# A change to a kernel

A Trainium2 kernel in raw Bass. Each change is traced through the code before it is run; then its result is given, and at the end why.

## The inputs

From the reference program:

~~~python
D_MODEL = 1024
BATCH = 1
SEQ = 256
DEPTH = 2
N_A_LAYERS = DEPTH // 2
N_B_LAYERS = DEPTH - N_A_LAYERS
D_FF = ((8 * D_MODEL // 3) + 127) // 128 * 128
CONV_WIDTH = 31
HEAD_DIM = 128
N_HEADS = D_MODEL // HEAD_DIM
MOBA_BLOCK = 256
MOBA_TOPK = 3
Q_CHUNK = 32
RMS_EPS = 1e-6
LN_EPS = 1e-5
MACARON_WEIGHT = 0.5
NEG_INF = -1e30
GRID_W = 64
NORM_EPS = 1e-6
NA_HEADS = 8
NA_HEAD_DIM = 64
NA_WIDTH = NA_HEADS * NA_HEAD_DIM
NA_KH_MAX = 8
NA_KW = 16
SSD_D_INNER = D_MODEL
SSD_HEAD_DIM = 64
SSD_HEADS = SSD_D_INNER // SSD_HEAD_DIM
SSD_GROUPS = 4
SSD_STATE = 128
SSD_CONV = 4
SSD_CHUNK = 128
SSD_CONV_DIM = SSD_D_INNER + 2 * SSD_GROUPS * SSD_STATE
DT_MIN = 0.001
DT_MAX = 0.1
EVEN_SPLITS = [NA_WIDTH, 2 * NA_WIDTH, 3 * NA_WIDTH,
               3 * NA_WIDTH + SSD_D_INNER,
               3 * NA_WIDTH + SSD_D_INNER + SSD_CONV_DIM]
EVEN_IN_WIDTH = 3 * NA_WIDTH + SSD_D_INNER + SSD_CONV_DIM + 2 * SSD_HEADS
EVEN_MIX_WIDTH = NA_WIDTH + SSD_D_INNER
def setup_inputs(seed=0):
    out = dict(first_inputs(seed))
    for name, value in second_inputs(seed + 1).items():
        if name != "x":
            out[name + "_2"] = value
    return out
def setup_inputs(seed=0):
    import zlib
    import numpy as np
    out = dict(_drawn_inputs(seed))
    spreads = {}
    factors = {'ffn_norm_post': 3.133,
     'kv_norm': 3.862,
     'even_mix_norm_2': 4.556,
     'na_q_norm_2': 8.0,
     'na_k_norm_2': 8.0,
     'na_rel_bias_2': 8.0,
     'ssd_conv_b_2': 8.0,
     'ssd_D_2': 200.0,
     'ssd_out_norm_2': 6.736,
     'odd_mix_norm_2': 8.0,
     'gqa_q_norm_2': 8.0,
     'gqa_k_norm_2': 8.0,
     'ffn_norm_2': 5.234}
    for name, (base, spread) in spreads.items():
        noise = np.random.default_rng([zlib.crc32(name.encode()), seed]).standard_normal(out[name].shape)
        drawn = base * np.exp(spread * noise) if base else spread * noise
        out[name] = __import__('jax').numpy.asarray(drawn.astype(out[name].dtype))
    for name, factor in factors.items():
        out[name] = (out[name] * factor).astype(out[name].dtype)
    return out
~~~

## The kernel

This version passes the check below. Parts that the changes do not touch are left out, as marked.

~~~python
from contextlib import ExitStack
import numpy as np
import concourse.bass as bass
from concourse import mybir
F32 = mybir.dt.float32
F32R = mybir.dt.float32r
ACT = mybir.ActivationFunctionType
ALU = mybir.AluOpType
AX = mybir.AxisListType
D = 1024
FF = 2816
NJ = FF // 256
# ... lines 13 to 17 left out
WINDOW = 160
NF = WINDOW // 2
# ... lines 20 to 25 left out
def _layout(table, items):
    at = 0
    for name, n in items:
        table[name] = (at, n)
# ... lines 30 to 36 stand in the diff
N_DFT = 3 * WINDOW + 256
def fourier():
    w = 2 * np.pi * (np.arange(NF) + 0.5) / WINDOW
    c = np.zeros((128, N_DFT))
    def there(at, pos, rows):
        a = pos[:, None] * w
        c[rows, at:at + WINDOW] = np.concatenate([np.cos(a), -np.sin(a)], axis=1)
    there(DFT["main"], np.arange(128) + TAPS - 1, slice(0, 128))
    there(DFT["tail"], np.arange(TAPS - 1), slice(128 - TAPS + 1, 128))
    there(DFT["taps"], TAPS - 1 - np.arange(TAPS), slice(0, TAPS))
    a = w[:, None] * (np.arange(128) + TAPS - 1)
    c[0:NF, DFT["back"]:] = np.concatenate([np.cos(a), -np.sin(a)], axis=1) * 2 / WINDOW
    return c
def constants():
    c = np.zeros((128, N_CST), np.float32)
    def put(name, v):
        a, n = CST[name]
        c[:, a:a + n] = v.reshape(128, n)
    i = np.arange(128)
    put("ident", np.eye(128))
    put("tf", (i[:, None] <= i[None, :]))
    put("tb", (i[:, None] >= i[None, :]))
    put("ones", np.ones((128, 128)))
    put("uf", (i[:, None] > i[None, :]))
    put("ub", (i[:, None] < i[None, :]))
    put("mf", np.where(i[:, None] <= i[None, :], 0.0, NEG))
    put("mb", np.where(i[:, None] >= i[None, :], 0.0, NEG))
# ... lines 64 to 70 stand in the diff
    kc = np.arange(64)
    inside = (kc[None] >= st[:, None]) & (kc[None] < st[:, None] + 16)
    put("win", np.where(inside, 0.0, NEG))
    t = i[:, None] + 128 * np.arange(2)[None, :]
    freqs = (np.float32(10000.0) ** (-np.arange(0, 32, 2, dtype=np.float32) / np.float32(32))).astype(np.float32)
    ang = np.concatenate([(t // 64).astype(np.float32)[:, :, None] * freqs,
                          (t % 64).astype(np.float32)[:, :, None] * freqs], axis=-1)
    put("cos", np.repeat(np.cos(ang), 2, axis=-1))
    s = np.repeat(np.sin(ang), 2, axis=-1)
    s[:, :, 0::2] *= -1.0
    put("sin", s)
    put("dft", fourier())
    return c
def pack_stream(i):
    out = []
    def cols(w, spans):
        w = np.concatenate([w[:, a:b] for a, b in spans], axis=1)
        v = w.reshape(2, 4, 128, 512).transpose(0, 2, 1, 3).reshape(2, 128, 2048)
        out.extend([v[0], v[1]])
    def rows(w, r0):
# ... lines 91 to 133 left out
    return np.stack([v[n] for n in GAINS])
# ... lines 135 to 189 left out
        self.engine, self.seen = engine, {}
    def wait_ge(self, steps, *step):
        if isinstance(self.engine, Silent):
            return
        n = steps.at[step]
        if self.seen.get(steps, 0) < n:
            self.engine.wait_ge(steps.sem, n)
            self.seen[steps] = n
class Room:
    pass
def spread(ap, at, n):
    dims = [list(d) for d in ap.ap]
    return bass.AP(tensor=ap.tensor, offset=ap.offset, ap=dims[:at] + [[0, n]] + dims[at:])
def build(nc, x_in, w_in, rows_in, small_in, cols_in, bias_in, taps_in, rpb_in, cst_in, out):
    ctx = ExitStack()
    with ctx:
        def sb(name, shape, dt=F32, stack=ctx):
            return stack.enter_context(nc.sbuf_tensor(name, shape, dt))
# ... lines 208 to 211 left out
        ps = ctx.enter_context(nc.psum_tensor("ps", [128, 4096], F32))
        def bank(b, n=1):
            return ps[:, 512 * b:512 * (b + n)]
# ... lines 215 to 223 left out
        xn = sb("xn", [128, 2, D])
        tmp = sb("tmp", [128, D])
        ident = sb("ident", [128, 128])
# ... lines 227 to 280 left out
                cv.ya = sb("ya", [128, 2, D], F32, ph)
# ... lines 282 to 284 left out
        with ExitStack() as ph:
# ... lines 286 to 290 left out
            at.vv = sb("vv", [128, 2, D], F32, ph)
            at.dm = sb("dm", [128, 2, 256], F32, ph)
# ... lines 293 to 295 left out
        with ExitStack() as ph:
            ev = Room()
            with ExitStack() as same:
                ev.zs = sb("zs", [128, 2, D], F32, same)
            ev.oTh = sb("oTh", [128, 4, 2, 128], F32R, ph)
            ev.oTl = sb("oTl", [128, 4, 2, 128], F32R, ph)
            with ExitStack() as same:
# ... lines 303 to 309 stand in the diff
            ev.dz = sb("dz", [128, 8, 64], F32, ph)
            ev.dec = sb("dec", [128, 4, 16], F32, ph)
            ev.dte = sb("dte", [128, 2, 16], F32, ph)
            ev.gqk = sb("gqk", [128, 64], F32, ph)
            with ExitStack() as same:
                ev.nab0 = sb("nabfirst", [128, 2, 512], F32, same)
# ... lines 316 to 322 stand in the diff
            ev.sm = sb("smn", [128, 36], F32, ph)
            with ExitStack() as ph2:
                ev.xp = sb("xp", [128, 4, 260], F32, ph2)
# ... lines 326 to 332 left out
        with ExitStack() as ph:
            od = Room()
            od.qg = sb("qg", [128, 2, D], F32, ph)
# ... lines 336 to 352 left out
        formed = steps("formed")
        scored, valued = steps("scored"), steps("valued")
        squared, act_hi, silu, hT_hi = steps("squared"), steps("act_hi"), steps("silu"), steps("hT_hi")
        kept, exped, copied = steps("kept"), steps("exped"), steps("copied")
        act_lo, hT_lo, scaled, added, product = steps("act_lo"), steps("hT_lo"), steps("scaled"), steps("added"), steps("product")
        peaked, weighed, convolved, roped, made = steps("peaked"), steps("weighed"), steps("convolved"), steps("roped"), steps("made")
# ... lines 359 to 364 left out
        const_in = {n: steps("in_" + n) for n in ("dm", "win", "tri", "mask", "sel", "cs", "dft")}
# ... lines 366 to 381 left out
        def M_of(u, r):
            return ev.xc[:, 4 * (u % 2) + 2 * r:4 * (u % 2) + 2 * r + 2, :].rearrange("p c (u n) -> p (c u) n", u=2)
# ... lines 384 to 424 left out
            def fill(self, most, done):
                while most and self.room(done):
                    self.need(self.next + 1)
                    most -= 1
# ... lines 429 to 432 left out
        def tensor_program(pe, on):
            emptied = {}
# ... lines 435 to 438 left out
            def mm(o, lhs, rhs, start, stop):
                return pe.matmul(o, lhs, rhs, start=start, stop=stop, skip_group_check=False)
# ... lines 441 to 513 left out
            def turn_in(name, t):
                on.wait_ge(ident_in)
                on.wait_ge(scaled, name, t)
                for b in range(2):
                    clear(6 + b)
                    transposes(6 + b, [xn[:, t, 512 * b + 128 * k:512 * b + 128 * k + 128] for k in range(4)]).then_inc(*flipped(name, t, b))
# ... lines 520 to 563 left out
            def spectrum(j):
                n = j - 4
                if 0 <= n < 4:
# ... lines 567 to 569 left out
                    on.wait_ge(made, "dft")
                    on.wait_ge(made, "taps")
                    h, l = (table(p, "taps", NF, NF * part) for p in (cv.dfh, cv.dfl))
                    mm3(bank(b)[0:NF, :], h, l, cv.th[:, u], cv.tl[:, u], True, True).then_inc(*formed("taps", n))
                    emptied[b] = [(copied, "spectra", n)]
            def conv():
# ... lines 576 to 578 left out
                on.wait_ge(made, "dft")
# ... lines 580 to 582 left out
                def forward(j, w):
# ... lines 584 to 592 left out
                    m.then_inc(*formed("window", j, w))
                    emptied[b] = [(product, "crossed", j, w)]
                def back(j, w):
# ... lines 596 to 603 left out
                    m.then_inc(*formed("conv", j, w))
                    if j >= 2 or w:
                        emptied[b] = [(copied, "ya", j, w)]
                def both(j):
# ... lines 608 to 629 left out
                def begin(t, beside=None):
                    for b in range(2):
                        on.wait_ge(kept, "ya", t, b)
                        clear(6 + b)
                        transposes(6 + b, [cv.ya[:, t, 512 * b + 128 * k:512 * b + 128 * k + 128] for k in range(4)]).then_inc(*flipped("convout", t, b))
# ... lines 635 to 739 left out
            def even():
# ... lines 741 to 743 left out
                def group(i, mid=None):
                    project_t("evenmix", p0 + 4 + 2 * i, (xTh, xTl), 4 - 4 * (i % 2), [(copied, "tap", i, n) for n in range(2)], mid)
                def sums():
# ... lines 747 to 761 stand in the diff
                    clear(b, b + 1)
                    for g in range(4):
                        m = mm(bank(b + g // 2)[:, 256 * (g % 2):256 * (g % 2) + 256], ev.xc[:, 8 + g, 128 * t:128 * t + 128],
                               ev.xc[:, 12 + g, :], True, True)
                    m.then_inc(*formed("cb", t))
                    emptied[b] = emptied[b + 1] = [(copied, "cb", t)]
                def qk_part(j, t):
                    project("evenmix", p0 + 12 + 2 * j, t, 6 + t, (made, "qk", j, t))
                def qk_turn(j, t, b):
# ... lines 771 to 773 left out
                    emptied[b] = [(copied, "qk", j, t)]
                def x_turn(b):
                    on.wait_ge(silu, "xc", 5 + 2 * b)
                    for t in range(2):
                        clear(t)
                        transposes(t, [ev.xc[:, 4 * b + k, 128 * t:128 * t + 128] for k in range(4)]).then_inc(*flipped("xs", t, b))
# ... lines 780 to 787 stand in the diff
                    for r in range(2):
                        g = 64 * r + 32 * l
                        mm(bank(2 + r), ev.trir[g:g + 32, 3, :], ev.rows[g:g + 32, 4 * q:4 * q + 4, :], False, False)
                    for r in range(2):
                        g = 64 * r + 32 * l
                        mm(bank(2 + r), ev.trir[g:g + 32, 4, :], spread(ev.selr[g:g + 32, 4 * q:4 * q + 4], 2, 128), False, True).then_inc(*formed("decay", u, r))
                        emptied[2 + r] = [(exped, "decay", u, r)]
                def outputs(u):
                    l, q = u // 4, u % 4
# ... lines 797 to 808 stand in the diff
                def crossing(l):
                    clear(0, 1)
                    on.wait_ge(made, "xe", l)
                    on.wait_ge(copied, "cb", 1)
                    for g in range(4):
                        m = mm(bank(g // 2)[:, 256 * (g % 2):256 * (g % 2) + 256], ev.cb[:, 1 - l, g, 128 * l:128 * l + 128],
                               xe_of(l)[:, 256 * g:256 * g + 256], True, True)
                    m.then_inc(*formed("off", l))
                    emptied[0] = emptied[1] = [(product, "off", l)]
                def v_part(t):
                    project("evenmix", p0 + 16, t, 6 + t, (copied, "vn", t))
                def turn_ssd(l):
                    on.wait_ge(made, "ssd_out", l)
                    b0 = 2 if l else 6
                    for b in range(2):
                        clear(b0 + b)
                        transposes(b0 + b, [xn[:, l, 512 * b + 128 * k:512 * b + 128 * k + 128] for k in range(4)]).then_inc(*flipped("ssd", l, b))
                        emptied[b0 + b] = [(act_lo, "ssd", l, b)]
                def scores(i):
                    clear(6, 7)
                    on.wait_ge(copied, "qk", 1, 1)
                    on.wait_ge(copied, "win")
# ... lines 831 to 857 left out
                def out_ssd(q, t, mid=None):
                    on.wait_ge(act_lo, "ssd", t, 1)
# ... lines 860 to 872 left out
                m.then_inc(*formed("dt"))
# ... lines 874 to 879 left out
                m.then_inc(*formed("dt_turned"))
# ... lines 881 to 1110 left out
        def scalar_program(act, on):
# ... lines 1112 to 1236 left out
            def conv():
# ... lines 1238 to 1248 left out
                def y_hi(j, w):
                    on.wait_ge(made, "y", j, w)
                    if j:
                        on.wait_ge(formed, "conv", j - 1, w)
                    act.activation(cv.yh[:, w, :, :], cv.y[:, w, :, :], ACT.Copy).then_inc(*act_hi("y", j, w))
                def keep(j):
                    on.wait_ge(formed, "conv", j, 1)
                    act.activation(cv.ya[:, :, 256 * j:256 * j + 256], halves(2 + j % 2, 2), ACT.Copy).then_inc(*copied("ya", j, 1))
                def keep_half(j, w):
                    on.wait_ge(formed, "conv", j, w)
                    act.activation(cv.ya[:, w, 256 * j:256 * j + 256], bank(2 + j % 2)[:, 256 * w:256 * w + 256], ACT.Copy).then_inc(*copied("ya", j, w))
# ... lines 1260 to 1327 left out
            def attn():
# ... lines 1329 to 1333 left out
                def heads(what, p, dst, j, b0, n, scale):
                    h = 4 * j + 2 * n
                    on.wait_ge(*(projected, p) if n == 0 else used(p))
                    act.activation(dst[:, h:h + 2, :], halves(b0 + n, 2), ACT.Copy, scale=scale).then_inc(*copied(what, j, n))
                def heads_q(j, b0, n):
                    heads("qT", p0 + 8 + 2 * j, at.qT, j, b0, n, float(128 ** -0.5))
                def scores(i):
                    for t in range(2):
# ... lines 1342 to 1346 left out
                        e.then_inc(*exped("moba", i, t))
# ... lines 1348 to 1408 left out
            def even():
# ... lines 1410 to 1416 left out
                def fixed():
                    on.wait_ge(const_in["tri"])
                    on.wait_ge(const_in["mask"])
                    on.wait_ge(const_in["sel"])
                    act.activation(ev.trir[:, 0, :], ident[:, :], ACT.Copy)
                    act.activation(ev.trir[:, 1:3, :], ev.act[:, 0:2, :], ACT.Copy).then_inc(*copied("masks"))
                    act.activation(ev.trir[:, 3, :], ev.tri[:, 2, :], ACT.Copy)
                    act.activation(ev.selr[:, :], ev.sel[:, 0:16], ACT.Copy, scale=-1.0)
                    on.wait_ge(const_in["win"])
                    act.activation(ev.winr[:, :], ev.win[:, :], ACT.Copy).then_inc(*copied("win"))
# ... lines 1427 to 1443 left out
                def step_exp():
                    on.wait_ge(made, "abs")
                    act.activation(d[2], d[1], ACT.Exp, scale=-1.0).then_inc(*exped("dt"))
                    on.wait_ge(small_in_)
                    act.activation(d[7][:, 0:32], small[:, a0:a0 + 32], ACT.Exp).then_inc(*exped("alog"))
                def step_log():
                    on.wait_ge(made, "one_more")
                    act.activation(d[4], d[3], ACT.Ln).then_inc(*copied("ln"))
# ... lines 1452 to 1460 stand in the diff
                def factors():
                    on.wait_ge(made, "dec")
                    act.activation(ev.dec[:, :, :], ev.dec[:, :, :], ACT.Exp).then_inc(*exped("dec"))
# ... lines 1464 to 1468 left out
                def qk_turn(j, t, b):
                    on.wait_ge(flipped, "qk", j, t)
                    on.wait_ge(convolved, "xp", 3, 1)
                    on.wait_ge(formed, "dt_turned")
                    act.activation((ev.kTn if j else ev.qTn)[:, :, 128 * t:128 * t + 128], halves(b), ACT.Copy).then_inc(*copied("qk", j, t))
                def x_turn(b):
                    for t in range(2):
                        on.wait_ge(flipped, "xs", t, b)
                        on.wait_ge(flipped, "evenmix", t, 1)
                        act.activation(xn[:, t, 512 * b:512 * b + 512], bank(t), ACT.Copy).then_inc(*copied("xs", t, b))
                def decays(u):
                    for r in range(2):
                        on.wait_ge(formed, "decay", u, r)
                        if u >= 2:
                            on.wait_ge(formed, "out", u - 2)
                        else:
                            on.wait_ge(flipped, "xs", 1, u)
                        act.activation(M_of(u, r), halves(2 + r), ACT.Exp).then_inc(*exped("decay", u, r))
# ... lines 1487 to 1489 left out
                def group_squares(l):
# ... lines 1491 to 1494 left out
                    a.then_inc(*squared("ssd", l))
                def turn_ssd(l):
                    for b in range(2):
                        on.wait_ge(flipped, "ssd", l, b)
                        on.wait_ge(multiplied, p0 + 17)
                        act.activation(xTh[:, 4 * b:4 * b + 4, l, :], halves((2 if l else 6) + b), ACT.Copy).then_inc(*act_hi("ssd", l, b))
                def scores(i):
                    P, a = hood_P(i), 12 * (i % 3)
                    for t in range(2):
# ... lines 1504 to 1507 left out
                        e.then_inc(*exped("hood", i, t))
                def turn(i, kk):
                    on.wait_ge(turned, "hood", i, kk)
# ... lines 1511 to 1517 stand in the diff
                    on.wait_ge(valued, "hood", i)
                    on.wait_ge(squared, "ssd", 1)
                    act.activation(ev.oTh[:, i, :, :], bank(5)[:, 0:256].rearrange("p (t n) -> p t n", t=2), ACT.Copy).then_inc(*act_hi("ohood", i))
# ... lines 1521 to 1534 left out
                on.wait_ge(formed, "dt")
# ... lines 1536 to 1546 left out
                gate(1, 0)
                ring.need(p0 + 10)
                ring.fill(1, p0 + 8)
# ... lines 1550 to 1557 stand in the diff
                ring.fill(1, p0 + 10)
                gate(2, 1)
                take(3, 0)
                sums()
# ... lines 1562 to 1568 stand in the diff
                gate(3, 1)
                qk_stat(0, 0)
                state_products(1)
# ... lines 1572 to 1632 left out
            def odd():
# ... lines 1634 to 1653 left out
                def scores(i):
                    for hh in range(2):
# ... lines 1656 to 1662 left out
                        e.then_inc(*exped("gqa", i, hh))
# ... lines 1664 to 1740 left out
        def vector_program(dve, on):
            TT, TS, STT = dve.tensor_tensor, dve.tensor_scalar, dve.scalar_tensor_tensor
            begun = []
            def split_half(p, n):
                u, step = slice(1024 * n, 1024 * n + 1024), (p,) if n else (p, "half")
                on.wait_ge(hi, *step)
                TT(wl[:, p, u], raw[:, p, u], wh[:, p, u].bitcast(F32), ALU.subtract).then_inc(*lo(*step))
                begun.append((p, n))
            def split(p):
# ... lines 1750 to 1755 left out
                TT(wl[:, p % RAW, :], raw[:, p % RAW, :], wh[:, p % RING, :].bitcast(F32), ALU.subtract).then_inc(*lo(p))
# ... lines 1757 to 1800 left out
            def tables(j):
# ... lines 1802 to 1807 left out
                if i < 8:
                    row, both = bias_row_of(i), cv.bhl[0:2, 512 * i:512 * i + 512]
# ... lines 1810 to 1879 left out
            def conv():
# ... lines 1881 to 1904 left out
                def y_lo(j, w):
                    on.wait_ge(act_hi, "y", j, w)
                    TT(cv.yl[:, w, :, :], cv.y[:, w, :, :], cv.yh[:, w, :, :].bitcast(F32), ALU.subtract).then_inc(*act_lo("y", j, w))
                def moments(j, ts=(0, 1)):
                    for t in ts:
                        on.wait_ge(copied, "ya", j, t if j >= 2 else 1)
                        bs = stat(("bn", t), 24)
                        dve.bn_stats(bs[:, 6 * j:6 * j + 6], cv.ya[:, t, 256 * j:256 * j + 256]).then_inc(*made("bn", t, j))
# ... lines 1913 to 1915 left out
                def normal(t):
                    on.wait_ge(made, "mv", t)
                    on.wait_ge(rstd, "ln", t)
                    for b in range(2):
                        u = cv.ya[:, t, 512 * b:512 * b + 512]
                        TS(u, u, stat(("mv", t), 2)[:, 0:1], stat(("r", "ln", t)), ALU.subtract, ALU.mult).then_inc(*kept("ya", t, b))
                def begin(t, b):
# ... lines 1923 to 1925 left out
                    TT(xTl[:, v, t, :], u, xTh[:, v, t, :].bitcast(F32), ALU.subtract).then_inc(*act_lo("convout", t, b))
# ... lines 1927 to 1992 left out
            def attn():
                p0 = FIRST["attn"]
                r = rooms["attn"]
                def scores(i):
                    on.wait_ge(scored, "moba", i)
                    on.wait_ge(const_in["dm"])
                    if i >= 3:
                        on.wait_ge(turned, "moba", i - 3, 1)
                    for t in range(2):
# ... lines 2002 to 2006 left out
                        v.then_inc(*weighed("moba", i, t))
                        on.wait_ge(weighed, "moba", i, t)
                        dve.tensor_reduce(r.sm[:, a:a + 2], P, AX.X, ALU.max, negate=True).then_inc(*peaked("moba", i, t))
                def scale(i):
                    for t in range(2):
                        a = 12 * (i % 3) + 6 * t
                        P = r.sc[:, i % 3, t, :, 0:128 * (t + 1)]
                        on.wait_ge(exped, "moba", i, t)
# ... lines 2015 to 2019 left out
                def values(i):
                    on.wait_ge(act_hi, "omoba", i)
                    d = slice(2 * i, 2 * i + 2)
                    TT(xTl[:, d, :, :], bank(moba_out(i)).rearrange("p (h t n) -> p h t n", h=2, t=2), xTh[:, d, :, :].bitcast(F32), ALU.subtract).then_inc(*act_lo("omoba", i))
# ... lines 2024 to 2062 left out
            def head_sum(dst, n, *name):
                on.wait_ge(squared, *name)
                dve.tensor_reduce(stat(("ss", *name), n), dst, AX.X, ALU.add).then_inc(*peaked(*name))
            def head_scale(dst, src, n, *name):
                on.wait_ge(rstd, *name)
                TT(dst, src.rearrange("p (h d) -> p h d", d=64), spread(stat(("r", *name), n), 2, 64), ALU.mult).then_inc(*made(*name))
            def even():
# ... lines 2070 to 2072 left out
                d3 = [ev.dz[:, i, :].rearrange("p (t n) -> p t n", t=2) for i in range(8)]
                cw0 = COLS["cw"][0]
                a2 = ev.act[:, 1, :]
                def heads(ap):
                    return ap.rearrange("p (h d) -> p h d", d=64)
# ... lines 2078 to 2087 left out
                def steps_begin():
                    on.wait_ge(formed, "dt_turned")
                    on.wait_ge(small_in_)
                    db = small[:, SMALL["dtb"][0]:SMALL["dtb"][0] + 32]
                    TT(d3[0], bank(3)[:, 0:64].rearrange("p (t n) -> p t n", t=2), spread(db, 1, 2), ALU.add).then_inc(*made("dt"))
                    on.wait_ge(made, "dt")
                    STT(d[1], d[0], -1.0, d[0], ALU.mult, ALU.max).then_inc(*made("abs"))
                def steps_middle():
                    on.wait_ge(exped, "dt")
                    TS(d[3], d[2], 1.0, None, ALU.add).then_inc(*made("one_more"))
                    on.wait_ge(made, "one_more")
                    STT(d[5], d[3], -1.0, d[2], ALU.add, ALU.subtract).then_inc(*made("off"))
# ... lines 2100 to 2102 left out
                def steps_end():
                    on.wait_ge(made, "off_by")
                    on.wait_ge(copied, "ln")
                    TT(d[4], d[4], d[5], ALU.subtract).then_inc(*made("log"))
# ... lines 2107 to 2130 stand in the diff
                def qk_sum(j, t):
                    head_sum(heads(ev.qn[:, t, :]), 8, "qk", j, t)
                def qk_scale(j, t):
                    dst = heads(ev.qn[:, t, :])
                    on.wait_ge(rstd, "qk", j, t)
                    v = TT(dst, heads(bank(6 + t)), spread(stat(("r", "qk", j, t), 8), 2, 64), ALU.mult)
                    v.then_inc(*made("qk", j, t))
                    if j == 0:
                        on.wait_ge(made, "gqk")
                        on.wait_ge(made, "qk", j, t)
                        TT(dst, dst, spread(ev.gqk[:, :], 1, 8), ALU.mult).then_inc(*made("qkg", j, t))
                def factors():
                    on.wait_ge(exped, "dec")
                    TT(ev.dte[:, 1, :], d3[0][:, 0, 0:16], ev.dec[:, 2, :], ALU.mult)
                    TT(ev.dte[:, 0, :], d3[0][:, 1, 16:32], ev.dec[:, 3, :], ALU.mult).then_inc(*made("dte"))
                def entering(l):
# ... lines 2147 to 2167 stand in the diff
                    on.wait_ge(*((made, "ssd_skip", 0) if l else (added, "d", 1)))
# ... lines 2169 to 2185 stand in the diff
                def normed(l):
                    ya = xn[:, l, :]
                    on.wait_ge(rstd, "ssd", l)
                    on.wait_ge(gain_in[GAINS.index("ssdnorm") % NGAIN], "ssdnorm")
                    rr = stat(("r", "ssd", l), 4)
                    for c in range(4):
                        u = slice(256 * c, 256 * c + 256)
                        v = STT(ya[:, u], ya[:, u], rr[:, c:c + 1], gain("ssdnorm")[:, u], ALU.mult, ALU.mult)
                    v.then_inc(*made("ssd_out", l))
                def turn_ssd(l):
                    for b in range(2):
                        on.wait_ge(act_hi, "ssd", l, b)
                        u = slice(4 * b, 4 * b + 4)
                        TT(xTl[:, u, l, :], halves((2 if l else 6) + b), xTh[:, u, l, :].bitcast(F32), ALU.subtract).then_inc(*act_lo("ssd", l, b))
                def scores(i):
# ... lines 2201 to 2204 left out
                    elif i == 2:
                        on.wait_ge(formed, "out", 7)
                    else:
                        on.wait_ge(formed, "off", 1)
                    for t in range(2):
# ... lines 2210 to 2213 left out
                        TT(P[:, t, :, :].rearrange("p h (j c) -> p h j c", c=64), rev, S.rearrange("p h (j c) -> p h j c", c=64),
                           ALU.add).then_inc(*weighed("hood", i, t))
                        on.wait_ge(weighed, "hood", i, t)
                        dve.tensor_reduce(ev.sm[:, a + 6 * t:a + 6 * t + 2], P[:, t, :, :], AX.X, ALU.max, negate=True).then_inc(*peaked("hood", i, t))
                def divide(i):
                    P, a = hood_P(i), 12 * (i % 3)
                    for t in range(2):
                        n = a + 6 * t
                        on.wait_ge(exped, "hood", i, t)
# ... lines 2223 to 2227 left out
                def values(i):
                    on.wait_ge(act_hi, "ohood", i)
                    TT(ev.oTl[:, i, :, :], bank(5)[:, 0:256].rearrange("p (t n) -> p t n", t=2), ev.oTh[:, i, :, :].bitcast(F32), ALU.subtract).then_inc(*act_lo("ohood", i))
                on.wait_ge(copied, "wd")
                TT(ev.wdl[:, :, :], wd, ev.wdh[:, :, :].bitcast(F32), ALU.subtract).then_inc(*made("wd"))
# ... lines 2233 to 2248 left out
                ring.need(p0 + 10)
                ring.fill(1, p0 + 8)
                steps_middle()
# ... lines 2252 to 2257 stand in the diff
                convolve(3, 0)
# ... lines 2259 to 2273 stand in the diff
                entering(0)
                ring.fill(1, p0 + 13)
                qk_sum(1, 0)
                weigh(1)
                qk_scale(1, 0)
# ... lines 2279 to 2306 stand in the diff
                ring.need(p0 + 22)
                scores(0)
                gated(1)
# ... lines 2310 to 2331 left out
            def odd():
                p0 = FIRST["odd"]
                r = rooms["odd"]
                def tables_of_gains():
                    on.wait_ge(const_in["cs"])
# ... lines 2337 to 2346 left out
                def rope(m, src, n, t, dst, *name):
# ... lines 2348 to 2354 left out
                    TT(a, src, spread(od.gcs[:, m, 0, t, :], 1, n), ALU.mult).then_inc(*made("rope", *name))
# ... lines 2356 to 2382 left out
                def scale(i):
                    for hh in range(2):
                        a = 12 * (i % 3) + 6 * hh
                        on.wait_ge(exped, "gqa", i, hh)
# ... lines 2387 to 2392 left out
                def values(i):
                    on.wait_ge(act_hi, "ogqa", i)
                    TT(xTl[:, i, :, :], bank(gqa_out(i))[:, 0:256].rearrange("p (t n) -> p t n", t=2), xTh[:, i, :, :].bitcast(F32), ALU.subtract).then_inc(*act_lo("ogqa", i))
# ... lines 2396 to 2444 left out
            TS(ones2[:, :], ident[:, :], 0.0, 1.0, ALU.mult, ALU.add).then_inc(*made("ones2"))
# ... lines 2446 to 2455 left out
        def gpsimd_program(pool, on):
            def root(name, ss, mul, add, n=1, to=None):
                v, r = stat(("v", *name), n), stat(("r", *name), n) if to is None else to
                pool.tensor_scalar(v, ss, mul, add, ALU.mult, ALU.add).then_inc(*mean(*name))
# ... lines 2460 to 2480 left out
            def even():
# ... lines 2482 to 2484 left out
                def qk_root(j, t):
                    mul, add = (1.0 / 64, 1e-6) if j else (1.0, 64e-6)
                    on.wait_ge(peaked, "qk", j, t)
                    root(("qk", j, t), stat(("ss", "qk", j, t), 8), mul, add, 8)
                def group_root(l):
                    on.wait_ge(squared, "ssd", l)
# ... lines 2491 to 2498 left out
            def odd():
                def head_root(name, n):
                    on.wait_ge(peaked, *name)
                    mul, add = (1.0 / 64, 1e-6) if name[0] == "kg" else (1.0, 64e-6)
# ... lines 2503 to 2526 left out
        def sync_program(sp, on):
# ... lines 2528 to 2553 left out
            def load_gains(first, last):
                for i in range(first, last + 1):
                    if i >= NGAIN:
                        on.wait_ge(*gain_used(GAINS[i - NGAIN]))
                    sp.dma_start(gains[:, i % NGAIN, :], spread(rows_in[i, :], 0, 128)).then_inc(*gain_in[i % NGAIN](GAINS[i], by=16))
            def constant(dst, name, n, step):
                a = CST[name][0]
# ... lines 2561 to 2568 stand in the diff
                    on.wait_ge(formed, "decay", 7, 1)
                dst = hood_bias(i)
                for r in range(4):
# ... lines 2572 to 2579 left out
            sp.dma_start(small[:, :], spread(small_in[0, :], 0, 128)).then_inc(*small_in_(by=16))
            sp.dma_start(cols[:, :], cols_in).then_inc(*cols_in_(by=16))
            load_gains(1, 2)
            constant(cv.df[:, :], "dft", N_DFT, "dft")
            on.wait_ge(pooled, "taps")
            sp.dma_start(cv.taps[0:TAPS, :], taps_in).then_inc(*taps_in_(by=16))
            sp.dma_start(cv.brow[:, :], spread(bias_in[0, 3072:4096], 0, 2)).then_inc(*bias_in_[2](by=16))
            on.wait_ge(squared, "pre00", 1)
            sp.dma_start(tmp[0:2, :], spread(bias_in[0, 2048:3072], 0, 2)).then_inc(*bias_in_[1](by=16))
            fetch(10)
            on.wait_ge(flipped, "pre00", 1, 1)
            sp.dma_start(xn[0:2, :, :], spread(bias_in[0, 0:2048], 0, 2).rearrange("p (t n) -> p t n", t=2)).then_inc(*bias_in_[0](by=16))
# ... lines 2592 to 2600 left out
            constant(at.dm[:, :, :].rearrange("p t n -> p (t n)"), "dm", 512, "dm")
# ... lines 2602 to 2604 left out
            load_gains(13, 14)
            fetch(167)
            load_gains(15, 16)
# ... lines 2608 to 2614 stand in the diff
            fetch(184)
            for i in range(1, 4):
                nab_load(i)
# ... lines 2618 to 2621 left out
            constant(od.cs[:, :, :, :].rearrange("p a t n -> p (a t n)"), "cos", 256, "cs")
# ... lines 2623 to 2630 left out
        def first_loads(act, on):
            act.dma_start(x[:, 0, :], x_v[:, 0, :]).then_inc(*x_in0(by=16))
            act.dma_start(ident[:, :], cst_in[:, 0:128]).then_inc(*ident_in(by=16))
# ... lines 2634 to 2641 left out
        for program, engine in programs:
# ... lines 2643 to 2664 left out
~~~

## The check

Each version is built for the chip and then run in the instruction-level simulator with its race detector on. The run must end, and the outputs must be finite and agree with the reference within bounds. A version can fail by a data race, a semaphore race, a deadlock, NaN or inf, wrong values, a read of memory that it has not written, or a refusal by the build. The simulator fills memory that was never written with NaN and refuses most reads of bytes that still belong to an earlier tile.

## Change 1, to the kernel above

~~~diff
--- before.py
+++ after.py
@@ -30,7 +30,7 @@
         at += n
     return at
 N_CST = _layout(CST, [("ident", 128), ("tf", 128), ("tb", 128), ("ones", 128), ("uf", 128), ("ub", 128), ("mf", 128), ("mb", 128),
-                      ("dm", 512), ("sel", 18), ("win", 64), ("cos", 128), ("sin", 128), ("dft", 3 * WINDOW + 256)])
+                      ("dm", 512), ("sel", 19), ("win", 64), ("cos", 128), ("sin", 128), ("dft", 3 * WINDOW + 256)])
 N_KEEP = 128
 N_COLS = _layout(COLS, [("cw", 64), ("cb", 16), ("wdt", 256), ("lng", 8), ("lnb", 8)])
 DFT = {"main": 0, "tail": WINDOW, "taps": 2 * WINDOW, "back": 3 * WINDOW}
@@ -64,7 +64,7 @@
     q = i[:, None, None] + 128 * np.arange(2)[None, :, None]
     k = np.arange(256)[None, None, :]
     head = np.arange(16)
-    put("sel", np.concatenate([i[:, None] % 16 == head, i[:, None] // 16 % 2 == 0, i[:, None] // 16 % 2 == 1], axis=1))
+    put("sel", np.concatenate([i[:, None] % 16 == head, i[:, None] // 16 % 2 == 0, i[:, None] // 16 % 2 == 1, 1 - 2 * (i[:, None] // 16 % 2)], axis=1))
     put("dm", np.where(k <= q, q - k, BIG))
     cq = i % 64
     st = np.clip(cq - 8, 0, 48)
@@ -303,7 +303,7 @@
                 ev.nab = sb("nab", [128, 2, 2, 512], F32, same)
             ev.rows = sb("rows", [128, 16, 128], F32R, ph)
             ev.cb = sb("cbm", [128, 2, 4, 256], F32, ph)
-            ev.xd = sb("xd", [128, 2, 2, 256], F32, ph)
+            ev.sk = sb("sk", [128, D], F32, ph)
             ev.vn = sb("vn", [128, 2, 512], F32, ph)
             ev.qn = sb("qn", [128, 2, 512], F32, ph)
             ev.xc = sb("xc", [128, 16, 256], F32, ph)
@@ -316,7 +316,7 @@
             ev.tri = sb("tri", [128, 5, 128], F32, ph)
             ev.act = sb("act", [128, 3, 128], F32, ph)
             ev.trir = sb("trir", [128, 5, 128], F32R, ph)
-            ev.sel = sb("sel", [128, 18], F32, ph)
+            ev.sel = sb("sel", [128, 19], F32, ph)
             ev.selr = sb("selr", [128, 16], F32R, ph)
             ev.win = sb("win", [128, 64], F32, ph)
             ev.winr = sb("winr", [128, 64], F32R, ph)
@@ -747,15 +747,19 @@
                     clear(2, 3)
                     on.wait_ge(const_in["tri"])
                     on.wait_ge(made, "a2")
+                    on.wait_ge(made, "ln2")
                     av = ev.dz[:, 1, :].rearrange("p (t n) -> p t n", t=2)
                     for n, (m, t, r) in enumerate(((0, 1, 0), (1, 0, 1), (3, 0, 0), (4, 1, 1))):
                         mm(bank(2)[:, 16 * n:16 * n + 16], ev.tri[:, m, :], av[:, t, 16 * r:16 * r + 16], True, True)
                     for r in range(2):
                         for t in range(2):
                             a = 64 * r + 32 * t
-                            m = mm(bank(3)[a:a + 32, 0:128], ev.act[:, 1, 64 * t + 32 * r:64 * t + 32 * r + 32], ev.tri[:, r, :], True, True)
+                            u = slice(64 * t + 32 * r, 64 * t + 32 * r + 32)
+                            mm(bank(3)[a:a + 32, 0:128], ev.act[:, 1, u], ev.tri[:, r, :], True, True)
+                            mm(bank(3)[a:a + 32, 128:256], ev.act[:, 1, u], ev.tri[:, r, :], True, False)
+                            m = mm(bank(3)[a:a + 32, 128:256], ev.act[:, 2, u], ident[:, :], False, True)
                     m.then_inc(*formed("sums"))
-                    emptied[2], emptied[3] = [(made, "dec")], [(made, "sums_lo")]
+                    emptied[2], emptied[3] = [(made, "dec")], [(made, "starts_low"), (copied, "starts")]
                 def state_products(t):
                     on.wait_ge(silu, "xc", 3)
                     b = 2 if t else 4
@@ -780,8 +784,8 @@
                         emptied[t] = [(copied, "xs", t, b)]
                 def decays(u):
                     l, q = u // 4, u % 4
-                    on.wait_ge(copied, "fr")
                     on.wait_ge(made, "rows")
+                    on.wait_ge(made, "starts_row")
                     for r in range(2):
                         clear(2 + r)
                         mm(bank(2 + r), ev.trir[:, 0, :], spread(ev.trir[:, 1 + r, :], 1, 4), True, False)
@@ -797,12 +801,11 @@
                     b = 4 + q // 2
                     if q % 2 == 0:
                         clear(b)
-                    on.wait_ge(made, "xd", u)
-                    on.wait_ge(weighed, "ssd", u, 1)
+                    on.wait_ge(copied, "xs", l, q // 2)
+                    on.wait_ge(weighed, "ssd", u)
                     for h in range(4):
-                        for r in range(2):
-                            hd = 4 * (q % 2) + h
-                            m = mm(bank(b)[:, 64 * hd:64 * hd + 64], M_of(u, r)[:, h, :], ev.xd[:, u % 2, r, 64 * h:64 * h + 64], r == 0, r == 1)
+                        hd, c = 4 * (q % 2) + h, 256 * q + 64 * h
+                        m = mm(bank(b)[:, 64 * hd:64 * hd + 64], M_of(u, 0)[:, h, :], xn[:, l, c:c + 64], True, True)
                     m.then_inc(*formed("out", u))
                     if q == 3:
                         emptied[4] = emptied[5] = [(made, "ssd_sum", l)]
@@ -1452,9 +1455,12 @@
                 def sums():
                     on.wait_ge(formed, "sums")
                     act.activation(ev.trir[:, 4, :], bank(3)[:, 0:128], ACT.Copy).then_inc(*copied("sums"))
-                def sum_rows():
+                def step_ln():
+                    on.wait_ge(made, "step_floor")
+                    act.activation(d[3], d[2], ACT.Ln).then_inc(*copied("ln_step"))
+                def starts():
                     on.wait_ge(made, "sums_row")
-                    act.activation(ev.trir[:, 4, :], ev.act[:, 2, :], ACT.Copy).then_inc(*copied("fr"))
+                    act.activation(ev.trir[:, 4, :], bank(3)[:, 128:256], ACT.Copy).then_inc(*copied("starts"))
                 def state_products(t):
                     on.wait_ge(formed, "cb", t)
                     act.activation(ev.cb[:, t, :, :], bank(2 if t else 4, 2).rearrange("p (g n) -> p g n", g=4), ACT.Copy).then_inc(*copied("cb", t))
@@ -1511,7 +1517,7 @@
                     if i >= 2:
                         on.wait_ge(valued, "hood", i - 2)
                     else:
-                        on.wait_ge(weighed, "ssd", 7, 1)
+                        on.wait_ge(weighed, "ssd", 7)
                         on.wait_ge(formed, "off", 1)
                     act.activation(hood_PT(i)[:, kk, :, :], halves(hood_bank(i, kk), 2), ACT.Copy).then_inc(*copied("hood", i, kk))
                 def values(i):
@@ -1550,8 +1556,9 @@
                 step_exp()
                 take(2, 0)
                 step_log()
+                ring.fill(1, p0 + 8)
+                step_ln()
                 gate(1, 1)
-                ring.fill(1, p0 + 8)
                 take(2, 1)
                 gate(2, 0)
                 ring.need(p0 + 12)
@@ -1562,7 +1569,7 @@
                 ring.fill(1, p0 + 10)
                 take(3, 1)
                 gate(3, 0)
-                sum_rows()
+                starts()
                 state_products(0)
                 ring.need(p0 + 14)
                 ring.fill(1, p0 + 12)
@@ -2107,24 +2114,32 @@
                     on.wait_ge(made, "log")
                     STT(d[0], d[0], 0.0, d[4], ALU.max, ALU.add).then_inc(*made("step"))
                     on.wait_ge(made, "step")
+                    TS(d[2], d[0], 1.0e-30, None, ALU.max).then_inc(*made("step_floor"))
                     on.wait_ge(exped, "alog")
                     STT(d3[1], d3[0], -1.0, spread(d[7][:, 0:32], 1, 2), ALU.mult, ALU.mult).then_inc(*made("a"))
                     on.wait_ge(made, "a")
                     on.wait_ge(copied, "masks")
                     dve.tensor_copy(a2.rearrange("p (m u h) -> p m u h", u=2, h=16),
                                     spread(d[1].rearrange("p (m h) -> p m h", h=16), 2, 2)).then_inc(*made("a2"))
+                def steps_ln():
+                    on.wait_ge(copied, "ln_step")
+                    TS(ev.act[:, 2, :].rearrange("p (m u h) -> p m u h", u=2, h=16),
+                       spread(d[3].rearrange("p (m h) -> p m h", h=16), 2, 2), -1.0, None, ALU.mult).then_inc(*made("ln2"))
                 def sums():
                     on.wait_ge(formed, "sums")
                     dve.tensor_copy(ev.dec[:, :, :], bank(2)[:, 0:64].rearrange("p (a h) -> p a h", a=4)).then_inc(*made("dec"))
+                    on.wait_ge(const_in["sel"])
+                    TS(ev.act[:, 0, :], bank(3)[:, 0:128], ev.sel[:, 17:18], None, ALU.mult).then_inc(*made("sums_low"))
+                    TS(ev.act[:, 1, :], bank(3)[:, 128:256], ev.sel[:, 17:18], None, ALU.mult).then_inc(*made("starts_low"))
+                    on.wait_ge(made, "sums_low")
                     on.wait_ge(copied, "sums")
-                    TT(ev.act[:, 0, :], bank(3)[:, 0:128], ev.trir[:, 4, :].bitcast(F32), ALU.subtract).then_inc(*made("sums_lo"))
-                    on.wait_ge(made, "sums_lo")
-                    on.wait_ge(const_in["sel"])
-                    TS(ev.act[:, 1, :], ev.act[:, 0, :], ev.sel[:, 17:18], None, ALU.mult).then_inc(*made("sums_lo_row"))
-                    on.wait_ge(made, "sums_lo_row")
-                    STT(ev.act[:, 2, :], ev.trir[:, 4, :].bitcast(F32), ev.sel[:, 16:17], ev.act[:, 1, :], ALU.mult, ALU.add).then_inc(*made("sums_row"))
+                    STT(ev.act[:, 2, :], ev.trir[:, 4, :].bitcast(F32), ev.sel[:, 18:19], ev.act[:, 0, :], ALU.mult, ALU.add).then_inc(*made("sums_row"))
                     on.wait_ge(made, "sums_row")
                     TT(ev.rows[:, :, :], spread(ev.act[:, 2, :], 1, 16), spread(ev.sel[:, 0:16], 2, 128), ALU.mult).then_inc(*made("rows"))
+                def starts():
+                    on.wait_ge(copied, "starts")
+                    on.wait_ge(made, "starts_low")
+                    STT(ev.trir[:, 4, :], ev.trir[:, 4, :].bitcast(F32), ev.sel[:, 18:19], ev.act[:, 1, :], ALU.mult, ALU.add).then_inc(*made("starts_row"))
                 def key_gain():
                     q, k = SMALL["naq"][0], SMALL["nak"][0]
                     TT(ev.gqk[:, :], small[:, q:q + 64], small[:, k:k + 64], ALU.mult).then_inc(*made("gqk"))
@@ -2147,21 +2162,13 @@
                     on.wait_ge(copied, "xs", 1 - l, 1)
                     on.wait_ge(made, "dte")
                     TT(xe_of(l).rearrange("p (h d) -> p h d", d=64), heads(xn[:, 1 - l, :]), spread(ev.dte[:, l, :], 2, 64), ALU.mult).then_inc(*made("xe", l))
-                def steps_x(u):
-                    l, q = u // 4, u % 4
-                    on.wait_ge(copied, "xs", l, q // 2)
-                    if u >= 2:
-                        on.wait_ge(formed, "out", u - 2)
-                    for r in range(2):
-                        v = TT(heads(ev.xd[:, u % 2, r, :]), heads(xn[:, l, 256 * q:256 * q + 256]),
-                               spread(d3[0][:, l, 16 * r + 4 * q:16 * r + 4 * q + 4], 2, 64), ALU.mult)
-                    v.then_inc(*made("xd", u))
                 def weigh(u):
                     l, q = u // 4, u % 4
                     on.wait_ge(copied, "cb", 1)
-                    for r in range(2):
-                        on.wait_ge(exped, "decay", u, r)
-                        TT(M_of(u, r), M_of(u, r), spread(ev.cb[:, l, q, 128 * l:128 * l + 128], 1, 4), ALU.mult).then_inc(*weighed("ssd", u, r))
+                    on.wait_ge(exped, "decay", u, 1)
+                    TT(M_of(u, 0), M_of(u, 0), M_of(u, 1), ALU.add).then_inc(*made("both", u))
+                    on.wait_ge(made, "both", u)
+                    TT(M_of(u, 0), M_of(u, 0), spread(ev.cb[:, l, q, 128 * l:128 * l + 128], 1, 4), ALU.mult).then_inc(*weighed("ssd", u))
                 def crossed(l):
                     on.wait_ge(formed, "off", l)
                     on.wait_ge(exped, "dec")
@@ -2169,17 +2176,19 @@
                     TT(heads(tmp[:, :]), heads(bank(0, 2)), spread(ev.dec[:, 1 - l, :], 2, 64), ALU.mult).then_inc(*product("off", l))
                 def skipped(l):
                     Dk = small[:, SMALL["dskip"][0]:SMALL["dskip"][0] + 16]
-                    on.wait_ge(made, "xd", 4 * l + 3)
-                    on.wait_ge(made, "xe", 1 - l)
-                    TT(heads(xn[:, l, :]), heads(xn[:, l, :]), spread(Dk, 2, 64), ALU.mult).then_inc(*made("xk", l))
+                    on.wait_ge(copied, "xs", l, 1)
+                    if l:
+                        on.wait_ge(made, "ssd_sum", 0)
+                    TT(heads(ev.sk[:, :]), heads(xn[:, l, :]), spread(Dk, 2, 64), ALU.mult).then_inc(*made("xk", l))
                     on.wait_ge(made, "xk", l)
                     on.wait_ge(product, "off", l)
-                    TT(xn[:, l, :], xn[:, l, :], tmp[:, :], ALU.add).then_inc(*made("ssd_skip", l))
+                    TT(ev.sk[:, :], ev.sk[:, :], tmp[:, :], ALU.add).then_inc(*made("ssd_skip", l))
                 def gated(l):
                     ya = xn[:, l, :]
                     on.wait_ge(formed, "out", 4 * l + 3)
                     on.wait_ge(made, "ssd_skip", l)
-                    TT(ya, ya, bank(4, 2), ALU.add).then_inc(*made("ssd_sum", l))
+                    on.wait_ge(made, "xe", 1 - l)
+                    TT(ya, ev.sk[:, :], bank(4, 2), ALU.add).then_inc(*made("ssd_sum", l))
                     on.wait_ge(made, "ssd_sum", l)
                     on.wait_ge(silu, "z", 1, l)
                     TT(ya, ya, ev.zs[:, l, :], ALU.mult).then_inc(*made("ssd_gate", l))
@@ -2252,6 +2261,7 @@
                 convolve(2, 0)
                 steps_end()
                 ring.fill(1, p0 + 8)
+                steps_ln()
                 convolve(2, 1)
                 ring.need(p0 + 12)
                 ring.fill(1, p0 + 10)
@@ -2259,15 +2269,14 @@
                 sums()
                 ring.fill(1, p0 + 10)
                 convolve(3, 1)
+                starts()
                 ring.need(p0 + 14)
                 ring.fill(1, p0 + 12)
                 qk_sum(0, 0)
                 factors()
-                steps_x(0)
                 qk_scale(0, 0)
                 ring.fill(1, p0 + 12)
                 qk_sum(0, 1)
-                steps_x(1)
                 weigh(0)
                 qk_scale(0, 1)
                 ring.need(p0 + 16)
@@ -2279,28 +2288,22 @@
                 entering(1)
                 ring.fill(1, p0 + 14)
                 crossed(0)
-                steps_x(2)
                 qk_sum(1, 1)
                 weigh(2)
                 ring.need(p0 + 18)
                 qk_scale(1, 1)
                 ring.fill(1, p0 + 15)
-                steps_x(3)
                 weigh(3)
                 ring.fill(1, p0 + 16)
                 skipped(0)
-                steps_x(4)
                 weigh(4)
                 gated(0)
                 crossed(1)
-                steps_x(5)
                 weigh(5)
                 normed(0)
-                steps_x(6)
                 weigh(6)
                 ring.fill(1, p0 + 17)
                 turn_ssd(0)
-                steps_x(7)
                 weigh(7)
                 skipped(1)
                 ring.fill(1, p0 + 18)
@@ -2561,8 +2564,7 @@
                 sp.dma_start(dst, cst_in[:, a:a + n]).then_inc(*const_in[step](by=16))
             def nab_load(i):
                 if i == 0:
-                    on.wait_ge(made, "rows")
-                    on.wait_ge(copied, "fr")
+                    on.wait_ge(made, "starts_row")
                 elif i == 1:
                     on.wait_ge(flipped, "qk", 1, 1)
                 elif i == 2:
@@ -2608,7 +2610,7 @@
             on.wait_ge(act_lo, "evenmix", 0, 1)
             constant(ev.tri[:, :, :].rearrange("p a n -> p (a n)"), "tf", 640, "tri")
             constant(ev.act[:, 0:2, :].rearrange("p a n -> p (a n)"), "mf", 256, "mask")
-            constant(ev.sel[:, :], "sel", 18, "sel")
+            constant(ev.sel[:, :], "sel", 19, "sel")
             constant(ev.win[:, :], "win", 64, "win")
             fetch(180)
             nab_load(0)
~~~

### Trace

1. The hunks, in order.
- `sel` grows from 18 to 19 columns, with a new column 1-2·odd, where odd = `i//16%2`.
- `ev.xd` [2,2,256] becomes `ev.sk` [D].
- Tensor `sums` waits for `ln2`. It also fills bank 3 columns 128:256 with an accumulating pair and has new `emptied` entries.
- `decays` waits for `starts_row`.
- `outputs` uses one matmul per head, reading `xn`.
- Scalar gains `step_ln` and `starts`. The hood `turn` wait and the call order change.
- Vector gains `step_floor`, `steps_ln`, new `sums` and `starts`. `steps_x` goes, and `weigh`, `skipped` and `gated` change, with their calls.
- `nab_load(0)` waits for `starts_row`, and the `sel` DMA takes 19 columns.

2. Shapes. `sel` concatenates 16+1+1+1 = 19 columns, matching the table, tensor and DMA. The constants behind `sel` are found by name. `xd` held 2·2·256 = 1024 floats and `sk` holds 1024, so nothing after it moves there; `sel` adds 4 bytes. Closed.

3. Is the algebra right? `a2` index m = 2t+r spans 32 columns at 64t+32r, matching `u`. Bank 3 columns 128:256 hold S plus (-ln step) through `ident`. `selr` carries -1, so decay is exp(S_i - S_j + ln step_j + mask). The target i is on the free axis and the source j on partitions. Weighting the sum of both directions by cb and contracting with unscaled `xn` equals the old sum over r with `xd`. On odd rows, hi·(-1)+value = lo; on even rows, hi·1+0 = hi. The pair is preserved.

4. Does the accumulation in bank 3 survive? For a = 0 the order is [0:128] start/stop, [128:256] start, then [128:256] without start. The second start clears bits of the finished group only, and the third adds. For a = 32, 64 and 96 the other quadrants are independent. The Trainium skill's PSUM page makes the zero region the bank times the written quadrants, so this closes.

5. Who writes the operands first? `ev.act[:,2]` is written by `steps_ln` before `ln2`, and the tensor queue waits for `ln2`. Its input d[3] comes from scalar `step_ln`, after `step_floor`. Earlier reads of d[2] and d[3] in the printed `off` precede `off_by`, for which Vector waits before `step_floor`; scalar's own Ln read of d[3] is covered by `copied "ln"`, for which Vector also waits before `step_floor`. The floor 1e-30 gives about -69, so no infinity. `act[:,1]` and `act[:,2]` are overwritten only after `formed("sums")`.

6. Can the queues lock? Scalar: `take(2,0)`, `step_log`, fill, `step_ln`. Vector: `convolve(2,0)`, `steps_end` (gives `step_floor`), fill, `steps_ln`, `convolve(2,1)`. Scalar's fill for p0+8 now stands before `step_ln`, so Vector's matching fill finds its data. `take(2,1)` follows `step_ln`, and Vector asks for it after `steps_ln`. Later, scalar `starts` waits for `sums_row`, and Vector `starts` comes after `convolve(3,1)`, whose `take(3,1)` precedes scalar `starts`. No cycle in the printed order.

7. Aliases. `nabfirst` is 1024 floats, and `tri` 640 plus `act` 384 is 1024, which suggests shared bytes. The last read of `act` is in Vector `starts`, whose increment `starts_row` the DMA awaits. The removed `copied "fr"` wait had covered `selr` and `trir[:,3]`; `starts_row` follows `copied "starts"`, later on scalar's strict queue.

8. `xn` as moving operand. `outputs(0)` waits for `copied "xs",0,0`, `outputs(3)` for `0,1` and `outputs(7)` for `1,1`. The overwrite in `gated(l)` waits for `formed "out",4l+3` and `xe,1-l`. Both matmul operands are F32. `sk` is rewritten at l=1 only after `ssd_sum 0`, and `tmp` is rewritten in `crossed(1)` after `ssd_skip 0`. M slots are rewritten after `formed out u-2`, which follows `weighed u-2` and thus both reads of M. `made "both"` separates the in-place pair.

9. Bank 3 readers. Scalar: `on.wait_ge(formed, "sums")`, then `act.activation(ev.trir[:, 4, :], bank(3)[:, 0:128], ...)`. Vector: the same wait, the `dec` copy from bank 2, `const_in["sel"]`, then `TS(ev.act[:, 0, :], bank(3)[:, 0:128], ...)` and `TS(ev.act[:, 1, :], bank(3)[:, 128:256], ...)`. The wait `copied "sums"` now stands after both, whereas the old code had its only bank 3 read behind it. Does anything else order them? Scalar `sums` follows `take(3,0)`, and Vector `sums` follows `convolve(3,0)`, which at most orders Vector after `take(3,0)`, not after scalar `sums`. The `sel` DMA is unrelated to that copy. So two engines may read bank 3, all four quadrants, together.

10. Is a read against a read harmless? The Trainium skill's page on PSUM says ScalarE-read with VectorE-read on one bank and quadrant raises `PSUM_COLLISION`, even on disjoint columns, and can return wrong data. By its VectorE cycle table the `dec` copy takes roughly (120+64)/0.96 = 190 ns and the scalar copy roughly (172+128)/1.2 = 250 ns, so overlap is plausible if both start at `formed("sums")`. The suspicion stays open.

11. The second scalar read of the bank, in `starts`, waits for `sums_row`, issued after both TS reads on Vector's strict queue. The bank's next tensor write waits for `starts_low` and `copied "starts"`, the latter following the scalar `sums` read. Only the first scalar copy is unordered against the two TS reads.

12. Weighing. Arithmetic, lifetimes and queue order hold in the printed lines. The one exposed place is bank 3 in `sums`, where the ordering wait moved behind the reads. Both sides are reads, so a checker that counts only writes would let it through; by the chip's bank rule it is a conflict. The forecast is a bank conflict reported as a race, with real doubt about whether read against read is reported.

Verdict before the run: it fails with a data race (chance of passing: 45 in 100).

### Result

The version failed with a data race.

~~~text
PsumBankConflict: PSUM bank conflict (core 0): DVE READ(ps) and the earlier Activation READ(ps) both use PSUM bank 3, partitions 0-31, and nothing orders them: the earlier instruction is Activation instruction #525 and engine DVE is only synchronized with Activation instructions through #524.
Prior Instruction I-9421 : ACT Activation wait:S[s_formed]>=23 out=[dt.float32r@trir_set+512:[[640, 128], [1, 128]]] in=[dt.float32@ps_set+1536:[[4096, 128], [1, 128]], 0, 1, 0] func=ActivationFunctionType.Copy  update:S[s_copied]++1
Current Instruction I-11414 : DVE TensorScalarPtr wait:S[s_in_sel]>=16 out=[dt.float32@act_set:[[384, 128], [1, 128]]] in=[dt.float32@ps_set+1536:[[4096, 128], [1, 128]], dt.float32@sel_set+17:[[19, 128], [1, 1]]] op0=AluOpType.mult reverse0=False op1=AluOpType.bypass reverse1=False apply_transpose=False is_tensor_scalar_addr=False is_scalar_tensor_tensor=False is_tensor_tensor_scan=False negate_second_output=False  update:S[s_made]++1
~~~

## Trying a fix

Step 9 found it: I-9421, Activation #525, is the `copied "sums"` copy; I-11414, the `sums_low` TS, reads the same `ps_set+1536` (3·512, bank 3) with DVE synchronized only through #524. The `starts_low` read shares the slip; the wait must precede both.

~~~diff
--- before.py
+++ after.py
@@ -2130,8 +2130,8 @@
                     dve.tensor_copy(ev.dec[:, :, :], bank(2)[:, 0:64].rearrange("p (a h) -> p a h", a=4)).then_inc(*made("dec"))
                     on.wait_ge(const_in["sel"])
+                    on.wait_ge(copied, "sums")
                     TS(ev.act[:, 0, :], bank(3)[:, 0:128], ev.sel[:, 17:18], None, ALU.mult).then_inc(*made("sums_low"))
                     TS(ev.act[:, 1, :], bank(3)[:, 128:256], ev.sel[:, 17:18], None, ALU.mult).then_inc(*made("starts_low"))
                     on.wait_ge(made, "sums_low")
-                    on.wait_ge(copied, "sums")
                     STT(ev.act[:, 2, :], ev.trir[:, 4, :].bitcast(F32), ev.sel[:, 18:19], ev.act[:, 0, :], ALU.mult, ALU.add).then_inc(*made("sums_row"))
                     on.wait_ge(made, "sums_row")
~~~

Both Vector reads of bank 3 now follow the scalar copy, and the later scalar read in `starts` already waits for `sums_row`, behind both. Scalar `sums` needs only `formed "sums"`, so the moved wait adds no cycle, and no count or space changes. The remaining risk is a second fault that the first one hid, in the new logarithm path, the reuse of `M_of` or left-out lines; the printed orders look sound. Chance of passing: 86 in 100.

The patched version passed the check.

The run confirms that the moved wait closes the reported pair and that no second fault shows in the simulator; the patched version was not run on a chip. The patch cures the fault. It gives up only the overlap of the scalar copy with the two Vector reads of bank 3, which the bank rule forbids anyway. The `dec` copy stays ahead of the wait, and no part of the change is lost.

## Why change 1 failed

The rule that decides the case stands in the message and on the Trainium skill's PSUM page: two engines' accesses to one bank and quadrant need an order even when both read. The old kernel had it, since `on.wait_ge(copied, "sums")` stood before the only bank 3 read in Vector `sums`.

A run on a chip could return wrong data: the skill page measured ScalarE-read with VectorE-read raising `PSUM_COLLISION`, mostly with wrong data, when they overlap. That overlap in this kernel was not run on a chip.

The trace in hindsight. The trace's forecast was right. Step 9 decided it, finding `copied "sums"` behind both TS reads; step 10 supplied the rule and step 11 correctly cleared the second scalar read. The result settles the open doubt of step 12, whether read against read is reported: it is. Step 6 rested partly on left-out lines (`take`, `gate` and the routines that `fill` calls), and step 7's shared bytes were a guess from sizes. The patched version makes its calls in the same order and passed, so the simulator found no deadlock and no lifetime fault there; the pass does not show which bytes are shared.

To carry over. When a change moves or adds a PSUM access on one engine, or the wait beside it, check that the access is still ordered, one way or the other, against every other engine's access to the same bank and quadrant; two reads conflict as well.
